# A change to a kernel

A Trainium2 kernel in Tile. Each change is traced through the code before it is run; then its result is given, and at the end why.

## The inputs

From the reference program:

~~~python
D_MODEL = 1024
BATCH = 1
SEQ = 512
DEPTH = 2
GRID_W = 64
CTX_LEN = 256
RET_HEADS = 4
RET_DK = 64
RET_DV = 128
RET_CHUNK = 128
RET_QK_W = RET_HEADS * RET_DK
RET_V_W = RET_HEADS * RET_DV
NA_HEADS = 8
NA_DH = 64
NA_KH = 8
NA_KW = 16
NA_W = NA_HEADS * NA_DH
MLA_HEADS = 8
MLA_Q_RANK = 256
MLA_KV_RANK = 256
MLA_NOPE = 64
MLA_ROPE = 32
MLA_DV = 64
MLA_V_W = MLA_HEADS * MLA_DV
D_FF = 4 * D_MODEL
ROPE_BASE = 10000.0
Q_BLOCK = 128
EPS = 1e-5
DEEPNORM_ALPHA = (2 * DEPTH) ** 0.25
DEEPNORM_BETA = (8 * DEPTH) ** -0.25
IN_SPLITS = (RET_QK_W, RET_QK_W, RET_V_W, RET_V_W, RET_V_W, NA_W, NA_W, NA_W,
             MLA_Q_RANK, MLA_KV_RANK, MLA_ROPE, D_MODEL, D_MODEL, D_MODEL)
IN_WIDTH = sum(IN_SPLITS)
kernel_name = 'hybrid_retention_natten_mla_dit_block'
_drawn_inputs = setup_inputs
def setup_inputs(seed: int = 0) -> dict:
    key = jax.random.key(seed)
    ks = jax.random.split(key, 24)
    f32 = jnp.float32
    L = DEPTH
    D = D_MODEL
    def nrm(k, shape, s):
        return s * jax.random.normal(k, shape, f32)
    base_decay = -(5.0 + jnp.arange(RET_HEADS, dtype=f32)) * float(np.log(2.0))
    return {
        'x': nrm(ks[0], (BATCH, SEQ, D), 1.0),
        'c': nrm(ks[1], (BATCH, D), 1.0),
        'ctx': nrm(ks[2], (BATCH, CTX_LEN, D), 1.0),
        'c_ctx': nrm(ks[3], (D,), 1.0),
        'w_ada': nrm(ks[4], (L, D, 6 * D), 0.5 * D ** -0.5),
        'b_ada': nrm(ks[5], (L, 6 * D), 0.01),
        'w_in': nrm(ks[6], (L, D, IN_WIDTH), D ** -0.5),
        'ret_log_decay': base_decay + nrm(ks[7], (L, 2, RET_HEADS), 0.1),
        'ret_gn_gain': 1.0 + nrm(ks[8], (L, RET_V_W), 0.02),
        'na_rpb': nrm(ks[9], (L, NA_HEADS, 2 * NA_KH - 1, 2 * NA_KW - 1), 0.1),
        'mla_q_norm': 1.0 + nrm(ks[10], (L, MLA_Q_RANK), 0.02),
        'mla_w_qup': nrm(ks[11], (L, MLA_Q_RANK, MLA_HEADS * (MLA_NOPE + MLA_ROPE)), MLA_Q_RANK ** -0.5),
        'mla_kv_norm': 1.0 + nrm(ks[12], (L, MLA_KV_RANK), 0.02),
        'mla_w_kvup': nrm(ks[13], (L, MLA_KV_RANK, MLA_HEADS * (MLA_NOPE + MLA_DV)), MLA_KV_RANK ** -0.5),
        'w_branch_ret': nrm(ks[14], (L, RET_V_W, D), DEEPNORM_BETA * RET_V_W ** -0.5),
        'w_branch_na': nrm(ks[15], (L, NA_W, D), DEEPNORM_BETA * NA_W ** -0.5),
        'w_branch_mla': nrm(ks[16], (L, MLA_V_W, D), DEEPNORM_BETA * MLA_V_W ** -0.5),
        'w_out': nrm(ks[17], (L, D, D), DEEPNORM_BETA * D ** -0.5),
        'w_ff1': nrm(ks[18], (L, D, D_FF), D ** -0.5),
        'w_ff2': nrm(ks[19], (L, D_FF, D), DEEPNORM_BETA * D_FF ** -0.5),
        'ln_gain': 1.0 + nrm(ks[20], (L, 2, D), 0.02),
        'ln_bias': nrm(ks[21], (L, 2, D), 0.01),
    }
def setup_inputs(seed=0):
    import zlib
    import numpy as np
    out = dict(_drawn_inputs(seed))
    spreads = {}
    factors = {'ctx': 5.032,
     'c_ctx': 4.182,
     'b_ada': 6.997,
     'ret_log_decay': 26.352,
     'ret_gn_gain': 8.0,
     'na_rpb': 64.0,
     'mla_q_norm': 8.0,
     'mla_w_qup': 8.0,
     'mla_kv_norm': 8.0,
     'mla_w_kvup': 5.608,
     'w_branch_na': 5.199,
     'w_branch_mla': 5.796,
     'ln_bias': 2.685}
    for name, (base, spread) in spreads.items():
        noise = np.random.default_rng([zlib.crc32(name.encode()), seed]).standard_normal(out[name].shape)
        drawn = base * np.exp(spread * noise) if base else spread * noise
        out[name] = jnp.asarray(drawn.astype(out[name].dtype))
    for name, factor in factors.items():
        out[name] = (out[name] * factor).astype(out[name].dtype)
    return out
~~~

## The kernel

This version passes the check below. Parts that the changes do not touch are left out, as marked.

~~~python
import math
from contextlib import ExitStack
import concourse.bass as bass
import concourse.tile as tile
from concourse import mybir
from concourse._compat import with_exitstack
F32 = mybir.dt.float32
F32R = mybir.dt.float32r
BF16 = mybir.dt.bfloat16
AF = mybir.ActivationFunctionType
ALU = mybir.AluOpType
AX = mybir.AxisListType.X
PSUM = bass.MemoryType.PSUM
DEPTH = 2
D = 1024
KT = D // 128
NX = 512
NZ = 256
GW = 64
EPS = 1e-5
ALPHA = (2 * DEPTH) ** 0.25
NEG = -1.0e30
MLA_SCALE = 96.0 ** -0.5
N_DBL = 30
N_SGL = 13
N_PT = 2
N_FT = 3
N_IDLE = 16
N_PIN = 38
OPEN_SPARE = True
OPEN_W = 1024
OPEN_ACT = True
N_W = 3
W_DVE = 512
PACE = (0.5, 0.67, 0.3, 0.4, 1.0)
WANT = ((4.0, 2.0, 4.0), (4.0, 2.0, 4.0))
class Units:
    def __init__(self):
        self.index = {}
        self.blocks = []
    def add(self, key, block):
        self.index[key] = len(self.blocks)
        self.blocks.append(block)
OFF = {}
# ... lines 45 to 70 left out
    def fm(w):
        k = w.shape[0] // 128
        return w.reshape(k, 128, w.shape[1]).transpose(1, 0, 2).reshape(128, -1)
# ... lines 74 to 76 left out
        def put(key, block):
            out[idx[(l,) + key], :, : block.shape[1]] = block
# ... lines 79 to 113 left out
SP_BADA, SP_GN, SP_QN, SP_KN, SP_LNG, SP_LNB, SP_LD = 0, 48, 52, 54, 56, 72, 88
SP_N = 96
# ... lines 116 to 118 left out
    def col(v):
        return v.reshape(-1, 128).T
# ... lines 121 to 129 left out
NA_START = (0, 8, 24, 32)
# ... lines 131 to 143 left out
TAB_N = 9
def tables():
    import numpy as np
    def ang(rot):
        t = np.arange(NX)
        n = rot // 4
        inv = (np.float32(10000.0) ** (-2.0 * np.arange(n, dtype=np.float32) / np.float32(rot // 2))).astype(np.float32)
        row, col = (t // GW).astype(np.float32), (t % GW).astype(np.float32)
        a = np.concatenate([row[:, None] * inv, col[:, None] * inv], axis=-1).astype(np.float32)
        return np.cos(a).T.astype(np.float32), np.sin(a).T.astype(np.float32)
# ... lines 154 to 173 left out
class Fill:
    def __init__(self):
        self.urgent = []
        self.jobs = []
        self.credit = 0.0
    def step(self):
        for queue in (self.urgent, self.jobs):
            while queue:
                c = next(queue[0], None)
                if c is not None:
                    return c
                queue.pop(0)
        return None
    def feed(self, want):
        self.credit += want
        while self.credit > 0:
            c = self.step()
            if c is None:
                self.credit = 0.0
                return
            self.credit -= c
    def finish(self, gen):
        if gen in self.urgent:
            self.urgent.remove(gen)
        for _ in gen:
            pass
    def rest(self):
        while self.step() is not None:
            pass
class Pending:
    def __init__(self):
        self.queue = []
    def add(self, gen):
        self.queue.append(gen)
    def step(self):
        while self.queue:
            if next(self.queue[0], "end") != "end":
                return
            self.queue.pop(0)
    def rest(self):
        while self.queue:
            self.step()
def cost(columns):
    return columns / 2400.0
@with_exitstack
def block_kernel(ctx, tc, xT, zT, cond, wu, sp, bias, tab, out):
    nc = tc.nc
    IDX = unit_index()
    const = ctx.enter_context(tc.tile_pool(name="const", bufs=1))
    dbls = ctx.enter_context(tc.tile_pool(name="dbls", bufs=N_DBL))
    sgls = ctx.enter_context(tc.tile_pool(name="sgls", bufs=N_SGL))
    pts_ = ctx.enter_context(tc.tile_pool(name="pts", bufs=N_PT))
    fts = ctx.enter_context(tc.tile_pool(name="fts", bufs=N_FT))
    wraw = ctx.enter_context(tc.tile_pool(name="wraw", bufs=3))
    graw = ctx.enter_context(tc.tile_pool(name="graw", bufs=1))
    wsp = ctx.enter_context(tc.tile_pool(name="wsp", bufs=N_W))
    small = ctx.enter_context(tc.tile_pool(name="small", bufs=4))
    dram = ctx.enter_context(tc.tile_pool(name="dram", bufs=1, space=bass.MemoryType.DRAM))
    ps_d = ctx.enter_context(tc.tile_pool(name="ps_d", bufs=3, space=PSUM))
    ps_s = ctx.enter_context(tc.tile_pool(name="ps_s", bufs=1, space=PSUM))
    ps_t = ctx.enter_context(tc.tile_pool(name="ps_t", bufs=1, space=PSUM))
    ps_o = ctx.enter_context(tc.tile_pool(name="ps_o", bufs=1, space=PSUM))
    count = [0]
    def nm(s):
        count[0] += 1
        return f"{s}_{count[0]}"
    def dbl(s="d"):
        return dbls.tile([128, 1024], F32, tag="dbl", name=nm(s))
    def sgl(s="s"):
        return sgls.tile([128, 512], F32, tag="sgl", name=nm(s))
    def ft(s="f"):
        return fts.tile([128, 512], F32, tag="ft", name=nm(s))
    def bank_d():
        return ps_d.tile([128, 512], F32, tag="pd", name=nm("pd"))
    def bank_s():
        return ps_s.tile([128, 1024], F32, tag="pss", name=nm("pss"))
    def bank_t():
        return ps_t.tile([128, 1024], F32, tag="pst", name=nm("pst"))
    def bank_o():
        return ps_o.tile([128, 512], F32, tag="pso", name=nm("pso"))
    class Turns:
        def __init__(self, alloc):
            self.alloc, self.left = alloc, []
        def __call__(self):
            if not self.left:
                t = self.alloc()
                self.left = [t[:, :512], t[:, 512:]]
            return self.left.pop(0)
    def tiny(n=4):
        return small.tile([128, 8], F32, tag="tiny", bufs=12, name=nm("tiny"))[:, :n]
    def R(ap):
        return ap.bitcast(F32R)
    act, dve, pool, pe, sync = nc.scalar, nc.vector, nc.gpsimd, nc.tensor, nc.sync
    fill, pend = Fill(), Pending()
    hooks = []
    def hi_of(dst, src, scale=1.0):
        act.activation(R(dst), src, AF.Copy, scale=scale)
    def lo_of(dst, src, hi, eng=None):
        (eng or dve).tensor_tensor(R(dst), src, hi, op=ALU.subtract)
    pins = [N_PIN]
    def fetch_in(dst, src):
        i = sync.dma_start(dst, src)
        if pins[0] > 0:
            pins[0] -= 1
            tc.keep_in_program_order(i)
    spt = []
    for l in range(DEPTH):
        t = const.tile([128, SP_N], F32, name=f"sp{l}")
        sync.dma_start(t, sp[l])
        spt.append(t)
    ctab = const.tile([128, 136], F32, name="ctab")
    sync.dma_start(ctab, tab[7, :, :136])
    ident = ctab[:, :128]
    half = const.tile([128, 4], F32, name="half")
    dve.memset(half, -0.5)
    ones = const.tile([128, 1], F32, name="ones")
    dve.memset(ones, 1.0 / D)
    def load(*key, spare=False):
        raw = dbl("wraw") if spare else wraw.tile([128, 1024], F32, tag="wraw", name=nm("wraw"))
        fetch_in(raw, wu[IDX[key]])
        return raw
    def weight(*key, own=False, spare=False, w_dve=W_DVE):
        raw = load(*key, spare=spare)
        if own:
            w = (dbl("w"), dbl("w"))
        else:
            t = wsp.tile([128, 2, 1024], F32, tag="wsp", name=nm("wsp"))
            w = (t[:, 0], t[:, 1])
        hi_of(w[0], raw)
        for eng, cols in ((dve, slice(0, w_dve)), (pool, slice(w_dve, 1024))):
            if cols.start < cols.stop:
                lo_of(w[1][:, cols], raw[:, cols], w[0][:, cols], eng)
        return w
    def weight_part(key, off, n):
        raw = sgl("wpr")[:, :n]
        fetch_in(raw, wu[IDX[key]][:, off : off + n])
        w = (dbl if n > 256 else sgl)("wp").rearrange("p (t n) -> p t n", t=2)
        w = (w[:, 0, :n], w[:, 1, :n])
        hi_of(w[0], raw)
        lo_of(w[1], raw, w[0])
        return w
    def mm3(ps, a, b, start, stop):
        pe.matmul(ps, R(a[0]), R(b[0]), start=start, stop=False)
        pe.matmul(ps, R(a[0]), R(b[1]), start=False, stop=False)
        pe.matmul(ps, R(a[1]), R(b[0]), start=False, stop=stop)
    def cut(pair, cols):
        return (pair[0][:, cols], pair[1][:, cols])
    def fm(ps, w, off, h, ks, nk):
        for k in ks:
            o = off + 128 * k
            mm3(ps, cut(w, slice(o, o + 128)), h[k], k == 0, k == nk - 1)
    def fm_groups(w, off, groups, nk):
        r = []
        for h, n in groups:
            p = bank_d()[:, :n]
            fm(p, w, off, h, range(nk), nk)
            r.append(p)
        return r
    mods = [const.tile([128, 48, 2], F32, name=f"mod{l}") for l in range(DEPTH)]
    MOD_ADJUST = ((0, 1), (1, 1), (0, 0.5 / ALPHA), (0, 1), (1, 1), (0, 1.0 / ALPHA))
    def conditioning():
        ts = [pts_.tile([128, 1536], F32, tag="pt", name=nm("cond")) for _ in range(2)]
        for i, t in enumerate(ts):
            c = t[:, :D]
            sync.dma_start(c, cond[i : i + 1, :].partition_broadcast(128))
            h = dbl("cth")
            act.activation(h, c, AF.Tanh, scale=0.5)
            dve.scalar_tensor_tensor(c, h, 1.0, c, ALU.add, ALU.mult)
        return [t[:, :D] for t in ts] + [ts[0][:, D:].bitcast(BF16)]
    def modulation(l, c, raw, cs, pinned=False, shared=()):
        for t in shared:
            h = dbl("prod")
# ... lines 346 to 356 left out
    class Paced:
        def __init__(self, gen):
            self.gen, self.credit = gen, 0.0
        def step(self, rate):
            self.credit += rate
            while self.credit >= 1.0:
                self.credit -= 1.0
                next(self.gen, None)
        def rest(self):
            for _ in self.gen:
                pass
    def modulations(units, cs):
        def fetch(u):
            t = graw.tile([128, 1024], F32, tag="graw", name=nm("graw"))
            sync.dma_start(t, wu[IDX[u[0], "ada", u[1]]])
            return t
        units = list(units)
        raw = fetch(units[0])
# ... lines 375 to 380 left out
    def mod(l, kind, f, tok):
        return mods[l][:, 8 * kind + f, tok : tok + 1]
    def halves(t, n):
        return [t[:, i * n : (i + 1) * n] for i in range(t.shape[-1] // n)]
    def new_operand(n, nk):
        if n == 512:
            return [tuple(halves(dbl("op"), 512)) for _ in range(nk)]
        if nk == 1:
            return [tuple(halves(sgl("op"), 256))]
        r = []
        for _ in range(nk // 2):
            a = halves(dbl("op"), 256)
            r += [(a[0], a[1]), (a[2], a[3])]
        return r
    def new_tiles(n, nk):
        r = []
        while len(r) < nk:
            r += halves(dbl("t"), n)
        return r[:nk]
    def split_into(pair, src, eng=None):
        hi_of(pair[0], src)
        lo_of(pair[1], src, pair[0], eng)
    def affine_split(pair, src, scale, shift, eng, by_act=False):
        t = sgl("mh")[:, : src.shape[-1]]
        if by_act:
            act.activation(t, src, AF.Identity, scale=scale, bias=shift)
        else:
            dve.tensor_scalar(t, src, scale, shift, op0=ALU.mult, op1=ALU.add)
        act.activation(R(pair[0]), src, AF.Identity, scale=scale, bias=shift)
        lo_of(pair[1], t, pair[0], eng)
    def transposed(src, nkt, ps):
        for k in range(nkt):
            pe.transpose(ps[:, 128 * k : 128 * k + 128], src[:, 128 * k : 128 * k + 128], ident)
        v = ps[:, : 128 * nkt].rearrange("p (k q) -> p k q", q=128)
        t = pts_.tile([128, 1536], F32, tag="pt", name=nm("pt"))[:, : 256 * nkt].rearrange("p (k q) -> p k q", q=256)
        for a in range(0, nkt, 4):
            n = min(4, nkt - a)
            hi_of(t[:, a : a + n, 0:128], v[:, a : a + n])
            lo_of(t[:, a : a + n, 128:256], v[:, a : a + n], t[:, a : a + n, 0:128])
        return [t[:, k] for k in range(nkt)]
    def soft(p, src, nmax, scale):
        s = tiny(2)
        act.activation(p, src, AF.Exp, bias=nmax, scale=scale, accum_out=s[:, 0:1])
        dve.reciprocal(s[:, 1:2], s[:, 0:1])
        dve.tensor_scalar(p, p, s[:, 1:2], 0.0, op0=ALU.mult, op1=ALU.add)
    def weighted(o, vts, pts):
        n = len(vts)
        for k in range(n):
            pe.matmul(o, R(vts[k]), R(pts[k]), start=k == 0, stop=k == n - 1)
    def gather_o(t, o, nblk):
        v = o[:, : 256 * nblk].rearrange("p (b q) -> p b q", q=256)
        tmp = sgl("go")[:, : 128 * nblk].rearrange("p (b q) -> p b q", q=128)
        act.activation(tmp, v[:, :, 128:256], AF.Copy)
        dve.tensor_tensor(t, v[:, :, 0:128], tmp, op=ALU.add)
    def fold(y, t, odd):
        a, b = (64, 0) if odd else (0, 64)
        n = t.shape[-1]
        s = sgl("fo")[:, :n]
        act.activation(s[a : a + 64], t[b : b + 64], AF.Copy)
        pool.tensor_tensor(y[a : a + 64], t[a : a + 64], s[a : a + 64], op=ALU.add)
    def v_tile(dst, ps, hd):
        n = ps.shape[-1] // hd
        v = ps.rearrange("p (h d) -> p h d", d=hd)
        d = dst[:, : 2 * hd * n].rearrange("p (h t d) -> p h t d", h=n, t=2)
        hi_of(d[:, :, 0], v)
        lo_of(d[:, :, 1], v, d[:, :, 0])
    def token_major(ps, lhs, ws, nk_unit, nk):
        for k in range(nk):
            w = ws[k // nk_unit]
            o = (k % nk_unit) * 256
            a = lhs(k)
            pe.matmul(ps, R(a[0]), R(w[0][:, o : o + 256]), start=k == 0, stop=False)
            pe.matmul(ps, R(a[1]), R(w[0][:, o : o + 256]), start=False, stop=False)
            pe.matmul(ps, R(a[0]), R(w[1][:, o : o + 256]), start=False, stop=k == nk - 1)
    def tok_tiles(h, n):
        def one(i):
            return lambda k: cut(h[k], slice(128 * i, 128 * i + 128))
        return [one(i) for i in range(n // 128)]
    def plain_item(get, pst, finish):
        st = {}
        def s0():
            scores, st["v"] = get()
            sps = st["s"]()
            for i in range(2):
                scores(sps[:, 256 * i : 256 * i + 256], i)
            m = tiny(2)
            dve.tensor_reduce(m, sps.rearrange("p (i n) -> p i n", i=2), AX, ALU.max, negate=True)
            p = st["p"] = sgl("p")
            for i in range(2):
                soft(p[:, 256 * i : 256 * i + 256], sps[:, 256 * i : 256 * i + 256], m[:, i : i + 1], 1.0)
        def s1():
            st["pt"] = transposed(st["p"], 4, pst())
        def s2():
            o = bank_o()
            for i in range(2):
                weighted(o[:, 256 * i : 256 * i + 256], st["v"], st["pt"][2 * i : 2 * i + 2])
            t = sgl("tz")[:, :256]
            gather_o(t.rearrange("p (b q) -> p b q", q=128), o, 2)
            finish(t)
        return st, (s0, s1, s2)
    def pipeline(items, lags, want):
        n = len(items)
        for t in range(n + lags[-1]):
            for s, lag in enumerate(lags):
                if 0 <= t - lag < n:
                    items[t - lag][s]()
                fill.feed(want / len(lags))
            for hook in hooks:
                hook()
    def token_sums(cols):
        ps = bank_o()
        for terms, c in cols:
            for i, t in enumerate(terms):
                pe.matmul(ps[:, c : c + 1], t, ones, start=i == 0, stop=i == len(terms) - 1)
        return ps
    def spread(ps, o, vec, n):
        for i in range(n // 128):
            pe.transpose(ps[:, o + 128 * i : o + 128 * i + 128], vec[:, i : i + 1].broadcast_to([128, 128]), ident)
    class Normed:
        def __init__(self, l, gain, n, banks):
            self.g = [spt[l][:, gain + i : gain + i + 1] for i in range(2)]
            self.n = n
            self.raw = [sgl("pr")[:, :n] for _ in range(2)]
            self.sq = [sgl("sq")[:, :n] for _ in range(2)]
            for i in range(2):
                act.activation(self.raw[i], banks[i], AF.Copy)
                act.activation(self.sq[i], banks[i], AF.Square)
        def sums(self):
            nt = self.n // 128
            ss = token_sums([([q[:, 128 * i : 128 * i + 128] for q in self.sq], i) for i in range(nt)])
            self.rs = tiny(nt)
            dve.tensor_scalar(self.rs, ss[:, :nt], D / 256.0, EPS, op0=ALU.mult, op1=ALU.add)
            pool.tensor_tensor(self.rs, self.rs, half[:, 0:1].broadcast_to([128, nt]), op=ALU.pow)
        def result(self):
            ps = bank_d()[:, : self.n]
            spread(ps, 0, self.rs, self.n)
            o = new_operand(self.n, 2)
            for i in range(2):
                dve.scalar_tensor_tensor(self.raw[i], self.raw[i], self.g[i], ps, ALU.mult, ALU.mult)
                split_into(o[i], self.raw[i])
            return o
    def mla(l, hx, hz, need, qn, kn, res, want, ahead):
# ... lines 523 to 525 left out
        ys = [[dram.tile([128, n], F32, name=f"my{l}_{i}_{n}") for i in range(4)] for n in ((NX, NZ) if need else (NX,))]
        res.extend(ys)
        krd = [dram.tile([32, 1024], F32, name=f"kr{l}_{i}") for i in range(2)]
        lhss = tok_tiles(kn[0], NX) + tok_tiles(kn[1], NZ)
        state = {}
        def prep_rope():
            krx, krz = new_operand(NX, 1)[0], new_operand(NZ, 1)[0]
            w = weight(l, "pkr", 0)
            ps, pz = fm_groups(w, 0, [(hx, NX), (hz, NZ)], KT)
            t = sgl("kr")
            dve.tensor_tensor(t[64:128], ps[64:128], ktab[64:128], op=ALU.mult)
            t2 = sgl("kr2")
            act.activation(t2[64:96], t[96:128], AF.Copy)
            pool.tensor_tensor(t[64:96], t[64:96], t2[64:96], op=ALU.add)
            hi_of(krx[0][64:96], t[64:96])
            lo_of(krx[1][64:96], t[64:96], krx[0][64:96])
            hi_of(krz[0][64:96], pz[64:96])
            lo_of(krz[1][64:96], pz[64:96], krz[0][64:96])
            for i in range(2):
                sync.dma_start(krd[0][:, 512 * i : 512 * i + 512], krx[i][64:96])
                for o in range(2):
                    sync.dma_start(krd[1][:, 512 * o + 256 * i : 512 * o + 256 * i + 256], krz[i][64:96])
        def prep_values(hg):
            vup = weight_part((l, "vup", hg), 0, 512)
            vs = new_tiles(512, 6)
            for i0 in range(0, 6, 2):
                ps = bank_d()
                for i in range(2):
                    p = ps[:, 256 * i : 256 * i + 256]
                    token_major(p, lhss[i0 + i], [vup], 2, 2)
                    v_tile(vs[i0 + i], p, 64)
            state["v", hg] = vs
        def prep_keys(pair):
            kup = weight_part((l, "kup", 0), 256 * pair, 256)
            ts = [dbl("k") for _ in range(3)]
            for t, d in zip(ts, (krd[0], krd[0], krd[1])):
                sync.dma_start(t[64:96], d)
            kx2 = [tuple(halves(t, 512)) for t in ts[:2]]
            a = halves(ts[2], 256)
            kz2 = [(a[0], a[1]), (a[2], a[3])]
            for src, dst2 in zip(fm_groups(kup, 0, [(kn[0], NX), (kn[1], NZ)], 2), (kx2, kz2)):
                hi_of(dst2[0][0][0:64], src[0:64])
                lo_of(dst2[0][1][0:64], src[0:64], dst2[0][0][0:64])
                t = sgl("kt")[:, : src.shape[-1]]
                act.activation(t[0:64], src[64:128], AF.Copy)
                hi_of(dst2[1][0][0:64], t[0:64])
                lo_of(dst2[1][1][0:64], t[0:64], dst2[1][0][0:64])
            state["k", pair] = (kx2, kz2)
            yield cost(6 * 768)
        def prep_query(head):
            qup = weight_part((l, "qup", head // 4), 256 * (head % 4), 256)
            pq = fm_groups(qup, 0, [(qn[0], NX)] + ([(qn[1], NZ)] if need else []), 2)
            qx, qz = new_operand(NX, 1)[0], None
            t = sgl("q")
            dve.tensor_tensor(t, pq[0], qtab, op=ALU.mult)
            t2 = sgl("q2")
            act.activation(t2[64:96], t[96:128], AF.Copy)
            pool.tensor_tensor(t[64:96], t[64:96], t2[64:96], op=ALU.add)
            hi_of(qx[0][0:96], t[0:96])
            lo_of(qx[1][0:96], t[0:96], qx[0][0:96])
            if need:
                qz = new_operand(NZ, 1)[0]
                t = sgl("qz")[:, :NZ]
                act.activation(t[0:96], pq[1][0:96], AF.Copy, scale=MLA_SCALE)
                hi_of(qz[0][0:96], t[0:96])
                lo_of(qz[1][0:96], t[0:96], qz[0][0:96])
            state["q", head] = (qx, qz)
            yield cost(6 * (768 if need else 512))
        def scores(ps, q, k, i):
            a = [x[0:96, 128 * i : 128 * i + 128] for x in q]
            mm3(ps, a, [x[0:96] for x in k], True, True)
        jobs = {}
        def begin(head):
            for g in jobs.pop(head):
                fill.finish(g)
        def queue_next(head):
            if head == 7:
                ahead()
                return
            jobs[head + 1] = ([prep_keys((head + 1) // 2)] if head % 2 else []) + [prep_query(head + 1)]
            fill.urgent.extend(jobs[head + 1])
        def done(head, g, t):
            odd = head % 2
            if not odd:
                state["y", g] = sgl("my")[:, : t.shape[-1]]
            y = state["y", g]
            fold(y, t, odd)
            if odd:
                sync.dma_start(ys[g][head // 2], y)
        def x_item(head, i):
            st = {}
            pair, odd = head // 2, head % 2
            def s0():
                if i == 0:
                    begin(head)
                qx = state["q", head][0]
                kx, kz = (state["k", pair][j][odd] for j in range(2))
                sps = bank_s()
                scores(sps[:, :512], qx, kx, i)
                scores(sps[:, 512:768], qx, kz, i)
                m = tiny(1)
                dve.tensor_reduce(m, sps[:, :768], AX, ALU.max, negate=True)
                p = st["p"] = dbl("p")[:, :768]
                soft(p, sps[:, :768], m, 1.0)
                if i == 0:
                    queue_next(head)
            def s1():
                st["pt"] = transposed(st["p"], 6, bank_t())
            def s2():
                if i == 0:
                    state["tx"] = sgl("tx")
                if i % 2 == 0:
                    state["o"] = bank_o()
                o, tx = state["o"], state["tx"]
                vh = [v[:, 128 * (head % 4) : 128 * (head % 4) + 128] for v in state["v", head // 4]]
                weighted(o[:, 256 * (i % 2) : 256 * (i % 2) + 256], vh, st["pt"])
                if i % 2:
                    gather_o(tx[:, 128 * i - 128 : 128 * i + 128].rearrange("p (b q) -> p b q", q=128), o, 2)
                if i == 3:
                    done(head, 0, tx)
            return s0, s1, s2
        def z_item(head):
            def get():
                qz = state["q", head][1]
                kz = state["k", head // 2][1][head % 2]
                vh = [v[:, 128 * (head % 4) : 128 * (head % 4) + 128] for v in state["v", head // 4]]
                return (lambda ps, i: scores(ps, qz, kz, i)), vh[4:6]
            st, stages = plain_item(get, bank_t, lambda t: done(head, 1, t))
            st["s"] = lambda: bank_s()[:, :512]
            return stages
        prep_rope()
        fill.feed(want)
        prep_values(0)
        fill.feed(want)
        jobs[0] = [prep_keys(0), prep_query(0)]
        begin_jobs = jobs[0]
        fill.finish(begin_jobs[0])
        fill.finish(begin_jobs[1])
        fill.feed(want)
        for hg in range(2):
            items = []
            for head in range(4 * hg, 4 * hg + 4):
                items += [x_item(head, i) for i in range(4)]
                if need:
                    items.append(z_item(head))
            pipeline(items, (0, 1, 2), want)
            if hg == 0:
                prep_values(1)
    class Natten:
        def __init__(self, l, hx, hz, need, res):
            self.l, self.hx, self.hz, self.need = l, hx, hz, need
            self.ys = [[dram.tile([128, n], F32, name=f"ny{l}_{i}_{n}") for i in range(4)]
                       for n in ((NX, NZ) if need else (NX,))]
            res.extend(self.ys)
            self.state = {}
            self.jobs = {}
            self.bank = Turns(bank_s)
            self.bank_t = Turns(bank_t)
            t = graw.tile([128, 1024], F32, tag="graw", name=nm("zbias"))
            self.zbias = halves(t, 512)
            for t in self.zbias:
                dve.memset(t[:, 256:512], 0.0)
        def values(self, hg):
            l = self.l
            lhss = tok_tiles(self.hx, NX) + tok_tiles(self.hz, NZ)
            wv = [weight(l, "nv", hg, j) for j in range(2)]
            vd = dram.tile([NX, 512], F32, name=f"vd{l}_{hg}")
            vz = new_tiles(512, 2)
            for i0 in range(0, 6, 2):
                ps = bank_d()
                for i in (i0, i0 + 1):
                    p = ps[:, 256 * (i - i0) : 256 * (i - i0) + 256]
                    token_major(p, lhss[i], wv, 4, KT)
                    d = sgl("nv") if i < 4 else vz[i - 4]
                    v_tile(d, p, 64)
                    if i < 4:
                        sync.dma_start(vd[128 * i : 128 * i + 128, :], d)
                yield cost(48 * 256)
            vcol = vd.rearrange("(r c) n -> c r n", c=GW)
            vx = new_tiles(512, 7)
            for i in range(7):
                sync.dma_start(vx[i], vcol[8 * i : 8 * i + 16])
            self.state["v", hg] = (vx, vz)
        def stacked(self, dst, src, scale, view, query):
            xs, low = dst
            for o, x in enumerate(xs):
                r, q = (slice(0, 64), slice(64, 128))[:: 1 - 2 * o]
                hi_of(view(x)[r], src[r], scale)
                lo = x[q] if query else low[r]
                dve.scalar_tensor_tensor(R(view(lo)), src[r], scale, view(x)[r], ALU.mult, ALU.subtract)
                if not query:
                    pool.tensor_copy(R(x[q]), x[r])
        def project(self, name, pair, scale, zneed):
            w = weight(self.l, name, pair)
            query = name == "nq"
            ps = fm_groups(w, 0, [(self.hx, NX)] + ([(self.hz, NZ)] if zneed else []), KT)
            x = halves(dbl("nop"), 512)
            xl = None if query else sgl("nlo")
            self.stacked((x, xl), ps[0].rearrange("p (r c) -> p c r", c=GW), scale, lambda t: t.rearrange("p (c r) -> p c r", c=GW), query)
            z = zl = None
            if zneed:
                z = halves(sgl("nop"), 256)
                zl = None if query else sgl("nlo")[:, :256]
                self.stacked((z, zl), ps[1], scale, lambda t: t, query)
            self.state[name, pair] = ((x, xl), (z, zl))
            yield cost(24 * (768 if zneed else 512))
        def scores(self, ps, q, qcols, k, kcols, o):
            rows = slice(64 * o, 64 * o + 64)
            pe.matmul(ps, R(q[0][o][:, qcols]), R(k[0][o][:, kcols]), start=True, stop=False)
            pe.matmul(ps, R(q[0][o][rows, qcols]), R(k[1][rows, kcols]), start=False, stop=True)
        def pair_jobs(self, pair):
            return [self.project("nk", pair, 1.0, True), self.project("nq", pair, 0.125, self.need)]
        def start(self):
            self.jobs[0] = [self.values(0)] + self.pair_jobs(0)
            fill.urgent.extend(self.jobs[0])
        def begin(self, pair):
            for g in self.jobs.pop(pair):
                fill.finish(g)
        def load_bias(self, n):
            if n < 32:
                head, b = divmod(n, 4)
                i = sync.dma_start(self.zbias[n % 2][:, :256], bias[self.l, head, b // 2, :, 256 * (b % 2) : 256 * (b % 2) + 256])
                if n < 2:
                    tc.keep_in_program_order(i)
        def queue_next(self, pair, ahead):
            if pair == 3:
                ahead()
                return
            self.jobs[pair + 1] = self.pair_jobs(pair + 1) + ([self.values(1)] if pair == 1 else [])
            fill.urgent.extend(self.jobs[pair + 1])
        def x_item(self, pair, o, b, ahead):
            st = {}
            state = self.state
            head = 2 * pair + o
            vc = slice(128 * (head % 4), 128 * (head % 4) + 128)
            keys = ((0, 2), (1, 3), (3, 5), (4, 6))[b]
            def s0():
                if o == 0 and b == 0:
                    self.begin(pair)
                n = 4 * head + b
                if n == 0:
                    self.load_bias(0)
                self.load_bias(n + 1)
                kx, kz = state["nk", pair]
                qx, _ = state["nq", pair]
                sps = self.bank()
                a = slice(128 * b, 128 * b + 128)
                k0 = 8 * NA_START[b]
                self.scores(sps[:, :256], qx, a, kx, slice(k0, k0 + 256), o)
                self.scores(sps[:, 256:], qx, a, kz, slice(0, 256), o)
                m = tiny(1)
                p = st["p"] = sgl("p")
                dve.tensor_tensor_reduce(p, sps, self.zbias[n % 2], -1.0, 3.0e38, ALU.add, ALU.min, m)
                soft(p, p, m, -1.0)
                if o == 0 and b == 0:
                    self.queue_next(pair, ahead)
            def s1():
                st["pt"] = transposed(st["p"], 4, self.bank_t())
            def s2():
                vx, vz = state["v", pair // 2]
                if b == 0:
                    state["tx"] = sgl("ntx")
                if b % 2 == 0:
                    state["o"] = bank_o()
                ops, tx = state["o"], state["tx"]
                j = b % 2
                vts = [vx[keys[0]][:, vc], vx[keys[1]][:, vc], vz[0][:, vc], vz[1][:, vc]]
                weighted(ops[:, 256 * j : 256 * j + 256], vts, st["pt"])
                if j:
                    gather_o(tx[:, 128 * b - 128 : 128 * b + 128].rearrange("p (b q) -> p b q", q=128), ops, 2)
                if b == 3:
                    if o == 0:
                        state["y"] = sgl("ny")
                    y = state["y"]
                    fold(y, tx, o)
                    if o:
                        yo = sgl("nyo")
                        pool.tensor_copy(yo.rearrange("p (r c) -> p c r", c=GW), y.rearrange("p (c r) -> p c r", c=GW))
                        sync.dma_start(self.ys[0][pair], yo)
            return s0, s1, s2
        def z_item(self, pair, o):
            state = self.state
            head = 2 * pair + o
            vc = slice(128 * (head % 4), 128 * (head % 4) + 128)
            def get():
                qz, kz, vz = state["nq", pair][1], state["nk", pair][1], state["v", pair // 2][1]
                def scores(ps, i):
                    self.scores(ps, qz, slice(128 * i, 128 * i + 128), kz, slice(0, 256), o)
                return scores, [vz[0][:, vc], vz[1][:, vc]]
            def finish(t):
                if o == 0:
                    state["yz"] = sgl("nyz")[:, :256]
                fold(state["yz"], t, o)
                if o:
                    sync.dma_start(self.ys[1][pair], state["yz"])
            st, stages = plain_item(get, self.bank_t, finish)
            st["s"] = self.bank
            return stages
        def run(self, want, ahead):
            items = []
            for head in range(8):
                items += [self.x_item(head // 2, head % 2, b, ahead) for b in range(4)]
                if self.need:
                    items.append(self.z_item(head // 2, head % 2))
            pipeline(items, (0, 2, 3), want)
    def ret_gates(l, hx, hz, need, store):
        tiles = (tok_tiles(hx, NX) + tok_tiles(hz, NZ))[: 6 if need else 4]
        for p2 in range(2):
            for i in range(len(tiles)):
                store[p2, i] = [dram.tile([128, 256], F32, name=f"gd{l}_{p2}_{i}_{dr}") for dr in range(2)]
        for p2 in range(2):
# ... lines 837 to 846 left out
    class Retention:
        def __init__(self, l, hx, hz, need, gates, res):
            self.l, self.hx, self.hz, self.need, self.gates = l, hx, hz, need, gates
            self.ys = [[dram.tile([128, n], F32, name=f"ry{l}_{i}_{n}") for i in range(4)]
                       for n in ((NX, NZ) if need else (NX,))]
            res.extend(self.ys)
            S = spt[l]
            e, u, d, r = tiny(8), tiny(8), tiny(8), tiny(8)
            lg = self.lg = const.tile([128, 8], F32, name=f"lg{l}")
            act.activation(e, S[:, SP_LD : SP_LD + 8], AF.Exp)
            dve.tensor_scalar(u, e, -1.0, 1.0, op0=ALU.mult, op1=ALU.add)
            dve.tensor_scalar(d, u, -1.0, 1.0, op0=ALU.mult, op1=ALU.add)
            act.activation(u, u, AF.Ln)
            dve.tensor_scalar(r, d, 1e-30, 0.0, op0=ALU.max, op1=ALU.add)
            dve.reciprocal(r, r)
            dve.tensor_tensor(r, r, e, op=ALU.mult)
            dve.tensor_tensor(u, u, r, op=ALU.mult)
            dve.tensor_scalar(d, d, 0.0, -1.0, op0=ALU.is_equal, op1=ALU.mult)
            dve.tensor_tensor(d, d, e, op=ALU.mult)
            dve.tensor_tensor(lg, u, d, op=ALU.add)
            kd = self.kd = const.tile([128, 2, 4, 2], F32, name=f"kd{l}")
            cd = self.cd = const.tile([128, 4], F32, name=f"cd{l}")
            for i in range(2):
                for dr in range(2):
                    dve.tensor_scalar(kd[:, i, :, dr], lg[:, 4 * dr : 4 * dr + 4], ctab[:, 130 + 2 * dr + i : 131 + 2 * dr + i], 0.0, op0=ALU.mult, op1=ALU.add)
            act.activation(kd, kd, AF.Exp)
            for dr in range(2):
                rows = slice(64 * dr, 64 * dr + 64)
                act.activation(cd[rows], lg[rows, 4 * dr : 4 * dr + 4], AF.Exp, scale=256.0)
            self.state = {}
            self.bank = Turns(bank_s)
        def prep(self, p2):
            l, need, lg = self.l, self.need, self.lg
            hx, hz = self.hx, self.hz
# ... lines 881 to 991 left out
        def item(self, p2, o, c):
# ... lines 993 to 996 left out
            def s0():
# ... lines 998 to 1009 left out
                for d, parts in ((0, ((0, 0, 256), (384, 0, 128))), (384, ((256, 256, 256), (0, 384, 128)))):
                    f = sgl("pf")[:, :384]
                    e = 0
                    for a, b, n in parts:
                        dve.tensor_tensor(f[:, e : e + n], sc[:, a : a + n], gm[o][:, b : b + n], op=ALU.mult)
                        e += n
                    split_into((t[:, d : d + 384], u[:, d : d + 384]), f, pool)
                st["p"] = [(t[:, :384], u[:, :384]), (t[:, 384:], u[:, 384:])]
            def s1():
                qx, qz, kx, kz, vs, gm, st1, st2, qc = self.state[p2]
                prob = st["p"]
                ops = bank_t().rearrange("p (t c h v) -> p t c h v", c=2, t=2, h=2)
                for ct in range(2):
                    for dr in range(2):
# ... lines 1024 to 1035 left out
                        for n, (a, b) in enumerate(mms):
                            pe.matmul(ops[:, dr, ct], R(a), R(b), start=n == 0, stop=n == len(mms) - 1)
                ov = st["ov"] = sgl("ro").rearrange("p (c t v) -> p c t v", c=2, t=2)
                for dr in range(2):
                    act.activation(ov[:, :, dr], ops[:, dr, :, 0], AF.Copy)
                    dve.tensor_tensor(ov[:, :, dr], ops[:, dr, :, 1], ov[:, :, dr], op=ALU.add)
                mv = small.tile([128, 4, 2], F32, tag="mv", name=nm("mv"))
                st6 = small.tile([128, 4, 6], F32, tag="st6", name=nm("st6"))
                rs = small.tile([128, 4], F32, tag="rs", name=nm("rs"))
# ... lines 1045 to 1054 left out
            def s2():
# ... lines 1056 to 1060 left out
                    self.state["y"] = [sgl("ry")[:, :n] for n in ((NX, NZ) if self.need else (NX,))]
                y = self.state["y"]
                dst = y[0][:, c0 : c0 + 256] if c < 2 else y[1]
                dve.tensor_scalar(dst, ps, spt[self.l][:, SP_GN + h : SP_GN + h + 1], 0.5, op0=ALU.mult, op1=ALU.mult)
                if c == (2 if self.need else 1):
                    for g in range(len(self.ys)):
                        sync.dma_start(self.ys[g][h], y[g])
            return s0, s1, s2
        def run(self, p2, want, later):
            hooks.append(lambda: later.step(PACE[0]))
            pipeline([self.item(p2, o, c) for o in range(2) for c in range(3 if self.need else 2)], (0, 2, 4), want)
            hooks.pop()
    def gate_tiles(l, groups, store):
        for b in range(3):
            for f in range(KT):
                store[b, f] = [dram.tile([128, n], F32, name=f"gg{l}_{b}_{f}_{n}") for _, n in groups]
        for b in (2, 1, 0):
            for f in range(KT):
                w = weight(l, f"g{b}", f)
                for g, (h, n) in enumerate(groups):
                    ps = bank_d()[:, :n]
                    fm(ps, w, 0, h, range(KT), KT)
                    t = ft("gate")[:, :n]
                    act.activation(t, ps, AF.Tanh, scale=0.5)
                    act.dma_start(store[b, f][g], t)
                    yield cost(24 * n)
    def branch_operands(sizes, y):
        ops = [new_operand(n, 4) for n in sizes]
        for g, n in enumerate(sizes):
            for k in range(4):
                t = sgl("yb")[:, :n]
                sync.dma_start(t, y[g][k])
                split_into(ops[g][k], t)
        return ops
    def branch(l, b, sizes, y, gates, total, final, later, ops=None):
        ops = ops or branch_operands(sizes, y)
        fresh = not total
        if fresh:
            total.extend(new_tiles(n, KT) for n in sizes)
        tiles = [(f, g, n) for f in range(KT) for g, n in enumerate(sizes)]
        def fetch(f, g, n):
            t = ft("gl")[:, :n]
            sync.dma_start(t, gates[b, f][g])
            return t
        ahead = fetch(*tiles[0])
        early = []
        for i, (f, g, n) in enumerate(tiles):
            if f % 2 == 0 and g == 0:
                w = weight(l, "br", b, f // 2)
                if final and f == 0:
                    bt = Turns(bank_t)
                    for ff, gg, nn in tiles[: 2 * len(sizes)]:
                        ps = (bank_d() if gg == 0 else bt())[:, :nn]
                        fm(ps, w, 512 * ff, ops[gg], range(3), 4)
                        early.append(ps)
            t = ahead
            if i + 1 < len(tiles):
                ahead = fetch(*tiles[i + 1])
            if early:
                ps = early.pop(0)
                fm(ps, w, 512 * (f % 2), ops[g], [3], 4)
            else:
# ... lines 1123 to 1127 left out
            else:
# ... lines 1129 to 1131 left out
                if final:
                    split_into(final[g][f], a, pool)
            if g == 0:
                later.step(PACE[1])
            yield cost(12 * n)
    class Stats:
        def __init__(self, n):
            self.n = n
            self.s, self.q = sgl("lns")[:, :n], sgl("lnq")[:, :n]
            self.first = None
        def add(self, f, u):
            if f == 0:
                act.activation(self.q, u, AF.Square)
                self.first = u
                return
            t = sgl("lnt")[:, : self.n]
            act.activation(t, u, AF.Square)
            dve.tensor_tensor(self.q, self.q, t, op=ALU.add)
            (pool if f % 2 else dve).tensor_tensor(self.s, self.first if f == 1 else self.s, u, op=ALU.add)
    def layer_norm(l, which, tok, us, st, dst, lm, kind, ready):
# ... lines 1152 to 1161 left out
        S = spt[l]
# ... lines 1163 to 1187 left out
    NAMES = (("pkv", 0), ("pkv", 1), ("pq", 0), ("pq", 1))
    def first_weights(l, which, **kw):
        return [weight(l, *NAMES[i], own=i >= 2, **kw) for i in which]
    def outer(banks, ws, h, k):
        for ps, w in zip(banks, ws):
            fm(ps, w, 0, h, [k], KT)
    def normed_all(specs, want):
        ns = [Normed(*s) for s in specs]
        for x in ns:
            x.sums()
        fill.feed(want)
        r = []
        for x in ns:
            r.append(x.result())
        return r
    xd = [dram.tile([128, NX], F32, name=f"xd{f}") for f in range(KT)]
# ... lines 1204 to 1207 left out
        for _ in range(N_IDLE):
# ... lines 1209 to 1215 left out
        def inputs(k):
            for kind in (1, 0):
                raw = dbl("ada")
                fetch_in(raw, wu[IDX[0, "ada", 8 * kind + k]])
                modulation(0, 8 * kind + k, raw, cs, shared=(1,) if kind == 0 else ())
            t, u = sgl("x0"), sgl("z0")[:, :NZ]
            fetch_in(t, xT[128 * k : 128 * k + 128, :])
            fetch_in(u, zT[128 * k : 128 * k + 128, :])
            return t, u
        tiles = inputs(0)
# ... lines 1226 to 1241 left out
        need = l < DEPTH - 1
        want = WANT[l]
# ... lines 1244 to 1272 left out
        later = Paced(iter(()))
# ... lines 1274 to 1296 left out
        for _ in branch(l, 0, sizes, y_ret, g_mix, total, yop, later, ops):
# ... lines 1298 to 1301 left out
        def nothing(f):
            pass
# ... lines 1304 to 1309 left out
            def finish(f, ps):
                dve.scalar_tensor_tensor(uu[f], ps, mod(l, 2, f, tok), uu[f], ALU.mult, ALU.add)
                st.add(f, uu[f])
# ... lines 1313 to 1390 left out
                        def ready(f, tok=tok, aa=aa):
                            if tok == 0:
                                sync.dma_start(xd[f], aa[f])
                    else:
                        def ready(f, cols=cols, aa=aa):
                            sync.dma_start(out[128 * f : 128 * f + 128, cols], aa[f])
# ... lines 1397 to 1421 left out
def kernel(**inputs):
# ... lines 1423 to 1436 left out
    aps = {k: nc.dram_tensor(k, v.shape, mybir.dt.from_np(v.dtype), kind="ExternalInput").ap() for k, v in arrays.items()}
    o = nc.dram_tensor("outT", (D, NX), F32, kind="ExternalOutput").ap()
# ... lines 1439 to 1443 left out
~~~

## The check

Each version is built for the chip and then run in the instruction-level simulator with its race detector on. The run must end, and the outputs must be finite and agree with the reference within bounds. A version can fail by a data race, a semaphore race, a deadlock, NaN or inf, wrong values, a read of memory that it has not written, or a refusal by the build. The simulator fills memory that was never written with NaN and refuses most reads of bytes that still belong to an earlier tile. Tile gives a tile its slot at its first write; tiles of one tag take their slots in the order in which the code first writes them, while other ready work may be reordered; a deadlock over slots is found when the kernel is built.

## Change 1, to the kernel above

~~~diff
--- before.py
+++ after.py
@@ -554,9 +554,20 @@
                     p = ps[:, 256 * i : 256 * i + 256]
                     token_major(p, lhss[i0 + i], [vup], 2, 2)
                     v_tile(vs[i0 + i], p, 64)
+                yield cost(12 * 256)
             state["v", hg] = vs
+        def fetch_pair(pair):
+            t = state["w", pair] = graw.tile([128, 1024], F32, tag="graw", name=nm("wpair"))
+            fetch_in(t[:, :512], wu[IDX[l, "qup", pair // 2]][:, 512 * (pair % 2) : 512 * (pair % 2) + 512])
+            fetch_in(t[:, 512:768], wu[IDX[l, "kup", 0]][:, 256 * pair : 256 * pair + 256])
+        def split_weight(raw):
+            w = sgl("wp")
+            w = (w[:, :256], w[:, 256:])
+            split_into(w, raw)
+            return w
         def prep_keys(pair):
-            kup = weight_part((l, "kup", 0), 256 * pair, 256)
+            kup = split_weight(state["w", pair][:, 512:768])
+            yield 0.0
             ts = [dbl("k") for _ in range(3)]
             for t, d in zip(ts, (krd[0], krd[0], krd[1])):
                 sync.dma_start(t[64:96], d)
@@ -573,7 +584,10 @@
             state["k", pair] = (kx2, kz2)
             yield cost(6 * 768)
         def prep_query(head):
-            qup = weight_part((l, "qup", head // 4), 256 * (head % 4), 256)
+            qup = split_weight(state["w", head // 2][:, 256 * (head % 2) : 256 * (head % 2) + 256])
+            if head % 2 and head < 7:
+                fetch_pair(head // 2 + 1)
+            yield 0.0
             pq = fm_groups(qup, 0, [(qn[0], NX)] + ([(qn[1], NZ)] if need else []), 2)
             qx, qz = new_operand(NX, 1)[0], None
             t = sgl("q")
@@ -602,8 +616,14 @@
             if head == 7:
                 ahead()
                 return
-            jobs[head + 1] = ([prep_keys((head + 1) // 2)] if head % 2 else []) + [prep_query(head + 1)]
-            fill.urgent.extend(jobs[head + 1])
+            new = ([prep_keys((head + 1) // 2)] if head % 2 else []) + [prep_query(head + 1)]
+            for g in new:
+                next(g)
+            jobs.setdefault(head + 1, []).extend(new)
+            if head == 2 and not need:
+                new.append(prep_values(1))
+                jobs[4] = new[-1:]
+            fill.urgent.extend(new)
         def done(head, g, t):
             odd = head % 2
             if not odd:
@@ -653,24 +673,27 @@
             st, stages = plain_item(get, bank_t, lambda t: done(head, 1, t))
             st["s"] = lambda: bank_s()[:, :512]
             return stages
+        fetch_pair(0)
         prep_rope()
         fill.feed(want)
-        prep_values(0)
+        for _ in prep_values(0):
+            pass
         fill.feed(want)
         jobs[0] = [prep_keys(0), prep_query(0)]
         begin_jobs = jobs[0]
         fill.finish(begin_jobs[0])
         fill.finish(begin_jobs[1])
         fill.feed(want)
-        for hg in range(2):
-            items = []
-            for head in range(4 * hg, 4 * hg + 4):
-                items += [x_item(head, i) for i in range(4)]
-                if need:
-                    items.append(z_item(head))
-            pipeline(items, (0, 1, 2), want)
-            if hg == 0:
-                prep_values(1)
+        items = [[], []]
+        for head in range(8):
+            items[head // 4] += [x_item(head, i) for i in range(4)] + ([z_item(head)] if need else [])
+        if need:
+            pipeline(items[0], (0, 1, 2), want)
+            for _ in prep_values(1):
+                pass
+            pipeline(items[1], (0, 1, 2), want)
+        else:
+            pipeline(items[0] + items[1], (0, 1, 2), want)
     class Natten:
         def __init__(self, l, hx, hz, need, res):
             self.l, self.hx, self.hz, self.need = l, hx, hz, need
@@ -681,10 +704,6 @@
             self.jobs = {}
             self.bank = Turns(bank_s)
             self.bank_t = Turns(bank_t)
-            t = graw.tile([128, 1024], F32, tag="graw", name=nm("zbias"))
-            self.zbias = halves(t, 512)
-            for t in self.zbias:
-                dve.memset(t[:, 256:512], 0.0)
         def values(self, hg):
             l = self.l
             lhss = tok_tiles(self.hx, NX) + tok_tiles(self.hz, NZ)
@@ -736,6 +755,10 @@
         def pair_jobs(self, pair):
             return [self.project("nk", pair, 1.0, True), self.project("nq", pair, 0.125, self.need)]
         def start(self):
+            t = graw.tile([128, 1024], F32, tag="graw", name=nm("zbias"))
+            self.zbias = halves(t, 512)
+            for t in self.zbias:
+                dve.memset(t[:, 256:512], 0.0)
             self.jobs[0] = [self.values(0)] + self.pair_jobs(0)
             fill.urgent.extend(self.jobs[0])
         def begin(self, pair):
~~~

### Trace

1. The diff, in order.
   - `prep_values` becomes a generator with three yields of `cost(12 * 256)`.
   - `fetch_pair` puts qup/kup columns in a `graw` tile (one buffer). `split_weight` makes one `sgl`.
   - `prep_keys` and `prep_query` split, then `yield 0.0`. An odd `prep_query` calls `fetch_pair` for the next pair.
   - `queue_next` advances each new generator once. At head 2 with `not need` it queues `prep_values(1)`, also under `jobs[4]`.
   - The main sequence adds `fetch_pair(0)`. With `need` it keeps two pipelines; otherwise it runs one over 32 items.
   - `zbias` moves from `Natten.__init__` to `start`, still tag `graw`.

2. Does `graw`, one slot, ever need two live tiles inside `mla`? `fetch_pair(0)` fills 512 qup columns (heads 0 and 1) and 256 kup columns. Its readers are `prep_keys(0)`, `prep_query(0)` and `prep_query(1)`. The last splits at `queue_next(0)` and only then calls `fetch_pair(1)`. Pair 1 is read at `queue_next(1)` by `prep_keys(1)` and `prep_query(2)`, then at `queue_next(2)` by `prep_query(3)`, which fetches pair 2. Pair 3 is fetched in `prep_query(5)` and last read in `prep_query(7)`, where `head < 7` blocks a further fetch. Each new first write follows every read of the old tile. Closed by the placement of `fetch_pair` after `split_weight`.

3. Are the columns right? For head 5 the old code took unit `qup,1` at 256*1. The new code loads pair 2 from `qup` unit 1, offset 512*0, and reads 256*(5 % 2) = 256. These agree. For pair 3 the offset is 512 and head 7 reads 256 of that, column 768 = 256*3. Kup uses offset 256*pair as before. Values close.

4. Does moving `zbias` leave a read before its write? `load_bias` and the add in `x_item` run in `run`. `begin(0)` there pops `jobs[0]`, which only `start` sets, so `start` has run and both the memsets and the name exist. The calls to `start` and the timing of `modulations` lie in omitted lines; nothing printed contradicts the order.

5. Are generators advanced safely? `next(g)` gets 0.0 from keys/query. `Fill.step` tests `c is not None`, so a zero cost does not end a job. `fill.finish` drains a partly run generator. `jobs.setdefault(4, []).extend(new)` leaves `jobs[4]` as values, keys 2, query 4. `state["v", 1]` therefore exists before head 4's `s2`. Closes.

6. New operands: `split_into` has ScalarE write the high part and VectorE the low part, all in SBUF from partition 0, 256 columns wide. Legal. `sgl("wp")` replaces a `wpr` plus a `wp`, now held from `queue_next` until the projection. In a `need` layer the long holders are about two `y`, one `tx`, two `qz`, two `wp`, one `p` and `qtab`: 9 of 13, with a few temporaries. No overflow is shown there.

7. The `dbl` tag has 30 slots, and `prep_values(1)` now overlaps the use of `state["v", 0]`. The right count is not the tiles alive in program order, because a previous item's transposes can be scheduled ahead. It is those whose last reader depends on the tile being placed or on a later tile of that tag.

8. Calibration on the unchanged case, `need`, an odd head, with keys and query of the next head prepared:
   - `hx`: `new_operand(512, 8)` form, 8; `hz`: 4.
   - `kn`: 2 + 1; `qn`: 2 + 1.
   - values of one group: six 512-wide halves, 3.
   - keys of two pairs: 6; `qx` of two heads: 2; the item's own `p`: 1.
   
   The sum is 12 + 3 + 3 + 3 + 6 + 2 + 1 = 30, exactly `N_DBL`. The creation of `hx` and `hz` is omitted, but `fm` indexes `h[k]` pairs for eight k and this is the printed helper's shape for them. Both should stay live for the Natten and retention projections; that those follow `mla` is inferred from the `ahead` hook and the `zbias` move.

9. Now the layer with `need` false, from head 2. `qn` is 2, so the base is 12 + 3 + 2 = 17. `queue_next(2)` queues query 3 (6*512/2400 = 1.28) and values 1 (3 * 1.28). While values 1 is built, at most: 17 + old values 3 + keys 1 3 + `qx` 2 and 3 + `vup` split 1 + new values 3 + `p` 1 = 30. This fits.

10. Head 3. The smallest entry of `WANT` is 2.0, so head 2's four items feed at least 8, more than the 5.12 queued. Values 1 is then complete. `queue_next(3)` queues keys 2 (1.92) and query 4 (1.28). Even at want 2 the three feeds of 0.67 start keys 2 in that trip, and query 4 follows by the next. Both precede the `p` of item (3, 2) in code order.

11. Place these in tag order at that time: base 17, values 0 3, values 1 3, keys of pair 1 3, keys of pair 2 3, `qx` 3 1. That is 30. `qx` of head 4 is the 31st, and the next `p` the 32nd.

12. Can any of the 30 be released first?
   - Values 0 are read by `weighted` for (3, 3), which needs its `p`, placed later.
   - Keys of pair 1 and `qx` 3 are read by `scores` of (3, 1) to (3, 3). `bank_s` has one buffer, and the `soft` that frees it writes a `p` that comes after `qx` 4 in the tag.
   - Values 1 and keys 2 wait for head 4, which needs `qx` 4.
   - `kn` and `qn` wait for `prep_keys(3)` and later queries; `hx` and `hz` for later projections.
   
   No release is independent of the waiting tile. Same-tag order forbids giving the `p` a slot ahead of `qx` 4. The result is a cycle over slots.

13. Did the earlier code avoid this? It drained the first pipeline, including head 3's `s2`, before `prep_values(1)`, so values 0 were dead when values 1 were placed. The removed boundary is what kept the count down.

14. Weighing: the indices, the `graw` hand-over and the generator protocol hold. The overlap of two value groups with two key pairs needs 32 `dbl` slots against 30 in the second layer. The omitted `hx`/`hz` allocation and branch order are the remaining doubt, though the first layer's exact 30 supports the count. The forecast is a slot deadlock found at build time.

Verdict before the run: it deadlocks (chance of passing: 17 in 100).

### Result

The version deadlocked.

~~~text
DeadlockException: Deadlock detected!
Tile pss_2666_17519 (needed by I-17520, InstMatmult from kernel.py::316) is waiting for a slot of tag 'pss' of pool 'ps_s' (bufs=1); all of that tag's slots are held by pss_2658_17485.
Tile p_2660_17494 (needed by I-17496, InstActivation from kernel.py::423) is waiting for a slot of tag 'dbl' of pool 'dbls' (bufs=30); all of that tag's slots are held by k_2522_16690, k_2523_16691, k_2638_17379, k_2639_17380, k_2640_17381, op_2284_15128, op_2285_15129, op_2286_15130, op_2287_15131, op_2347_15526, op_2348_15527, op_2349_15528, op_2350_15529, op_2351_15530, op_2352_15531, op_2353_15532, op_2354_15533, op_2391_15823, op_2405_15875, op_2406_15876, op_2414_15945, op_2415_15946, op_2587_17097, op_2648_17430, t_2437_16135, t_2438_16136, t_2439_16137, t_2594_17122, t_2595_17123, t_25 [cut]
Tile zbias_2828_18389 (needed by I-18390, InstMemset from kernel.py::761) is waiting for a slot of tag 'graw' of pool 'graw' (bufs=1); all of that tag's slots are held by wpair_2682_17605.
Tile wsp_2800_18227 (needed by I-18228, InstActivation from kernel.py::270) is waiting for a slot of tag 'wsp' of pool 'wsp' (bufs=3); all of that tag's slots are held by wsp_2750_17954, wsp_2765_18039, wsp_2778_18116.
Tile wraw_2831_18398 (needed by I-18399, InstDMACopy from kernel.py::275) is waiting for a slot of tag 'wraw' of pool 'wraw' (bufs=3); all of that tag's slots are held by wraw_2799_18225, wraw_2813_18306, wraw_2829_18392.
If the tiles on a line above must be live at the same time, raise bufs= for their tag or give some of them another tag.
  line 1462, in kernel: with tile.TileContext(nc) as tc:
~~~

## Trying a fix

Steps 11 and 12 found it. `p_2660` waits for `dbl`; holders include `k_2522`, `k_2523`, `k_2638` to `k_2640`, `op_2587` and, likely query 4, `op_2648`; the list is cut. One pair-1 key is already free, so demand is 31. Deferring `op_2648` supplies the missing slot.

~~~diff
--- before.py
+++ after.py
@@ -624,5 +624,5 @@
                 new.append(prep_values(1))
                 jobs[4] = new[-1:]
-            fill.urgent.extend(new)
+            fill.urgent.extend(new[:-1] if head == 3 and not need else new)
         def done(head, g, t):
             odd = head % 2
~~~

Query 4 stays in `jobs[4]`, and `begin(4)` builds its operand after head 3's last `p`. Head 3 then holds 17 + 3 + 3 + 2 + 3 + 1 slots plus one `p`: 30. By `begin(4)` the keys and query of head 3 can be freed. The risk is the exact fit: each `p` must wait for the previous item's transposes, which need only `bank_t`. One `sgl` split also lives longer. The single pipeline remains; passing is more likely than not. Chance of passing: 73 in 100.

The patched version passed the check.

The run confirms that the deferral removes the deadlock, which the build would have found, and that the version then passes in the simulator; it was not run on a chip. The patch cures the fault and keeps the single pipeline. It gives up one overlap: query 4's projection leaves head 3 and runs in `begin(4)`; its weight split stays early. The run does not measure the exact fit of 30. "Steps 11 and 12 found it" is too generous: both take `qx` 4 for the waiting tile. The 17 rests on left-out lines for hx and hz.

## Why change 1 failed

The rule, from the task text and the message: one tag's tiles take slots in first-write order, and a slot stays held while a reader of its tile has still to run. A tile that the old tiles' last readers wait for must therefore find a slot before any of those old tiles can go.

Before the change, the end of the first pipeline protected these lines: head 3's last `s2` came before `prep_values(1)` in the code, so every `p` of head 3 was placed ahead of the new values. With `need` false the change lets them overlap.

On a chip. The build stops while the instructions are being ordered, so no program exists and nothing reaches a chip.

The trace in hindsight. Steps 9 to 13 decided it, and the cause is right: new values beside old ones and the keys of two pairs. Some counts on the way were wrong.

- Step 8, "keys of two pairs: 6 … exactly `N_DBL`", is false. In an odd head the even head's `kx2[0]` is finished, so 5 and a sum of 29.
- Step 10, "start keys 2 in that trip", is false. It ignores that `self.credit -= c` can leave a debt; the name counter puts k_2638 to k_2640 in the trip of item (3, 1), after that item's `p`. Keys 2 and query 4 still precede p_2660, so the step's conclusion holds.
- Step 11, "keys of pair 1 3" and "`qx` of head 4 is the 31st", are false. Two key tiles of pair 1 remain, `qx` 4 already holds the 30th slot, and the blocked `p` is the 31st.
- Step 12 errs likewise on "`qx` 4" as the waiting tile, and on item (3, 1), whose `p` was placed before keys 2 and query 4; the blocked `p` is that of (3, 2).
- Step 14, "needs 32", should be 31, and its "the first layer's exact 30" falls with step 8.

Taking one tile, `qx` 4, out of head 3 was enough for the patched version to pass, which agrees with 31. Steps 4, 8 and 14 leaned on left-out lines. The message settles the 8 + 4 operands of hx and hz as live.

To carry over. When a change moves the building of a pool-held group from between two pipelines into the first one, count that tag's live tiles at the old group's last items, tile by tile with each one's last reader, and check whether the next tile in tag order must be written before any of them is freed.
